# Transformer blocks with memory, sparse, stick-breaking and forgetting attention

A Trainium2 kernel in Tile, and a series of changes to it. Each change is traced through the code, then its result is given.

The kernel runs a chain of FFN, memory, sparse, stick-breaking and forgetting-attention blocks over 512 tokens, with most fp32 matmul operands split into a high and a low part for TensorE. In `forget`, projections are cut into jobs whose steps a generator hands out through `feed` and `pace`, between the score, transpose and output matmuls of sixteen attention units. `pinned` passes each of these matmuls to `keep_in_program_order`, so TensorE takes them in the order of the code. After `self.tags = ("d",)`, job sums go through the two "d" banks of PSUM, and ScalarE or VectorE evacuates them into "x" tiles (five slots), `V` tiles (two slots) or `px` tiles (two slots). `forget_out` runs one iteration after its unit, multiplies the turned probabilities by `V[t // 2]` and writes the head pair `m[t]`, which the `w_fo` jobs and `project` read.

## The inputs

The reference program's inputs, by name, type and shape:

~~~text
x: float32 [1, 512, 1024]
mem: float32 [1, 256, 1024]
ffn1_norm_g: float32 [1, 1024]
ffn1_w_in: float32 [1, 1024, 5632]
ffn1_w_out: float32 [1, 2816, 1024]
mix_norm_g: float32 [1, 1024]
w_in: float32 [1, 1024, 9776]
q_norm_g: float32 [1, 64]
k_norm_g: float32 [1, 64]
cmp_pe_k: float32 [1, 32, 64]
cmp_w1_k: float32 [1, 2048, 256]
cmp_w2_k: float32 [1, 256, 64]
cmp_pe_v: float32 [1, 32, 64]
cmp_w1_v: float32 [1, 2048, 256]
cmp_w2_v: float32 [1, 256, 64]
conv_w: float32 [1, 3, 1024]
conv_b: float32 [1, 1024]
mem_norm_g: float32 [1, 1024]
w_mem_kv: float32 [1, 1024, 2048]
mem_q_norm_g: float32 [1, 256]
mem_k_norm_g: float32 [1, 256]
w_out: float32 [1, 1024, 1024]
ffn2_norm_g: float32 [1, 1024]
ffn2_w_in: float32 [1, 1024, 5632]
ffn2_w_out: float32 [1, 2816, 1024]
rel_bias: float32 [32, 16]
p_2: float32 [2, 1, 512, 256]
attn_norm_g_2: float32 [2, 1024]
sb_w_qkv_2: float32 [1, 1024, 3072]
sb_w_o_2: float32 [1, 1024, 1024]
shared_norm_g_2: float32 [1024]
shared_w_kvf_2: float32 [1024, 2064]
shared_b_f_2: float32 [16]
shared_k_norm_g_2: float32 [64]
fox_w_q_2: float32 [1, 1024, 1024]
fox_q_norm_g_2: float32 [1, 64]
fox_w_o_2: float32 [1, 1024, 1024]
ffn_norm_g_2: float32 [2, 1024]
ffn_w_gu_2: float32 [2, 1024, 5632]
ffn_w_d_2: float32 [2, 2816, 1024]
ple_norm_g_2: float32 [2, 1024]
ple_w_gate_2: float32 [2, 1024, 1024]
ple_w_proj_2: float32 [2, 256, 1024]
~~~

## The kernel

This version passes the check below. Parts that the changes do not touch are left out, as marked.

~~~python
import math
from contextlib import ExitStack
import numpy as np
import concourse.bass as bass
import concourse.tile as tile
from concourse import mybir
F32 = mybir.dt.float32
F32R = mybir.dt.float32r
BF16 = mybir.dt.bfloat16
AF = mybir.ActivationFunctionType
ALU = mybir.AluOpType
AX = mybir.AxisListType.X
P = 128
S = 512
D = 1024
KC = D // P
NT = S // P
FF = 2816
FC = FF // P
HD = 64
EPS = 1e-6
NEG = -1e30
CH = 1024
NM = 256
LV = 1040
LU = 384
EDGE = 24
def _stat(w):
    k, n = w.shape
    return w.reshape(k // P, P, n // P, P).transpose(2, 1, 0, 3)
def _mov(w):
    k, n = w.shape
    return w.reshape(2, 4, P, n // 256, 256).transpose(3, 0, 2, 1, 4)
def _padcols(w, n):
    return np.pad(w, ((0, 0), (0, n - w.shape[1])))
def _pcol(v):
    return v.reshape(-1, P).T
def _rep(v, n):
    return np.tile(v, n).reshape(-1, 1)
_COLS = [
# ... lines 41 to 45 left out
_OFF = {}
# ... lines 47 to 50 left out
NCOLS = _n
NSQ = 5
# ... lines 53 to 71 left out
def _pack(i):
# ... lines 73 to 94 left out
    a["w_c2"] = np.stack([np.tile(i[f"cmp_w2_{t}"][0].reshape(2, P, 64).transpose(1, 0, 2), (1, 1, 2)) for t in "kv"])
# ... lines 96 to 106 left out
    a["w_fq"] = _stat(i["fox_w_q_2"][0])
    a["w_fo"] = _stat(i["fox_w_o_2"][0])
    for l in range(2):
        a[f"w_pg{l}"] = _stat(i["ple_w_gate_2"][l])
# ... lines 111 to 119 left out
    cw = i["conv_w"][0]
    vals = {
        "g_ffn1": _pcol(i["ffn1_norm_g"][0]), "g_mix": _pcol(i["mix_norm_g"][0]), "g_mem": _pcol(i["mem_norm_g"][0]),
        "g_ffn2": _pcol(i["ffn2_norm_g"][0]), "g_at0": _pcol(an[0]), "g_ff0": _pcol(fn[0]), "g_pl0": _pcol(pn[0]),
        "g_sh": _pcol(i["shared_norm_g_2"]), "g_at1": _pcol(an[1]), "g_ff1": _pcol(fn[1]), "g_pl1": _pcol(pn[1]),
        "cw0": _pcol(cw[0]), "cw1": _pcol(cw[1]), "cw2": _pcol(cw[2]), "cb": _pcol(i["conv_b"][0]),
        "qg": _rep(i["q_norm_g"][0], 2), "kg": _rep(i["k_norm_g"][0], 2),
        "mqg": _pcol(i["mem_q_norm_g"][0]), "mkg": _pcol(i["mem_k_norm_g"][0]),
        "fqg": _rep(i["fox_q_norm_g_2"][0], 2), "fkg": _rep(i["shared_k_norm_g_2"], 2), "bf": bf,
        "pek": pe["k"], "pev": pe["v"], "valid": (p >= 31).astype(np.float32), "sel64": s64, "sel256": s256,
    }
    a["cols"] = np.concatenate([vals[n] for n, _ in _COLS], 1)
    return {n: np.ascontiguousarray(v, dtype=np.float32) for n, v in a.items()}
class Net:
    def __init__(self, ctx, tc, a, out):
        self.tc, self.nc, self.a, self.out = tc, tc.nc, a, out
        self.uid = self.turn = 0
        self.due, self.rest = [], []
        self.jobs, self.steps, self.pinned = None, 0, False
        self.tags = self.TAGS = ("d", "s", "t", "o")
        self.edge = ctx.enter_context(tc.tile_pool(name="edge", bufs=1, side="right"))
        self.edge.tile([P, EDGE], F32, name="edge", tag="edge")
        self.sb = ctx.enter_context(tc.tile_pool(name="sb", bufs=1))
        self.wp = ctx.enter_context(tc.tile_pool(name="wp", bufs=3))
        self.ps = ctx.enter_context(tc.tile_pool(name="ps", bufs=2, space=bass.MemoryType.PSUM))
        self.dr = ctx.enter_context(tc.tile_pool(name="dr", bufs=1, space=bass.MemoryType.DRAM))
    def t(self, pool, cols, tag, bufs=None, dt=F32, parts=P):
        self.uid += 1
        w = cols if pool is self.ps else -(-cols // 128) * 128 if dt == BF16 else -(-cols // 64) * 64
        x = pool.tile([parts, w], dt, name=f"{tag}_{self.uid}", tag=tag, bufs=bufs)
        return x if w == cols else x[:, :cols]
    def bank(self, tag):
        return self.t(self.ps, S, tag)
    def mm(self, out, lhs, rhs, **kw):
        i = self.nc.tensor.matmul(out, lhs, rhs, **kw)
        if self.pinned:
            self.tc.keep_in_program_order(i)
    def tr(self, out, src):
        i = self.nc.tensor.transpose(out, src, self.ident)
        if self.pinned:
            self.tc.keep_in_program_order(i)
    def dbank(self):
        self.turn += 1
        return self.bank(self.tags[self.turn % len(self.tags)])
    def split(self, h, lo, src, scale=None, on="act", lon="dve"):
        nc = self.nc
        if on == "act":
            nc.scalar.activation(h, src, AF.Copy, scale=1.0 if scale is None else scale)
        elif on == "pool":
            nc.gpsimd.tensor_scalar(h, src, 1.0 if scale is None else scale, 1.0, op0=ALU.mult, op1=ALU.mult)
        elif scale is None:
            nc.vector.tensor_copy(h, src)
        else:
            nc.vector.tensor_scalar(h, src, scale, None, op0=ALU.mult)
        hb = h.bitcast(F32)
        eng = nc.vector if lon == "dve" else nc.gpsimd
        if scale is None:
            eng.tensor_tensor(lo, src, hb, op=ALU.subtract)
        else:
            nc.vector.scalar_tensor_tensor(lo, src, scale, hb, op0=ALU.mult, op1=ALU.subtract)
    def weights(self, src, cols=CH, gain=None):
        nc = self.nc
        raw = self.t(self.wp, CH, "raw")
        nc.sync.dma_start(raw[:, :cols], src)
        if gain is not None:
            n = cols // gain.shape[1]
            v = raw[:, :cols].rearrange("p (k n) -> p k n", n=n)
# ... lines 187 to 190 left out
        return h, lo
    def mm3(self, out, lh, ll, rh, rl, first, last):
        mm = self.mm
        mm(out, lh, rh, start=first, stop=False)
        mm(out, lh, rl, start=False, stop=False)
        mm(out, ll, rh, start=False, stop=last)
    def dense(self, ps, src, acts, gain=None, n=S, first=None):
        k = len(acts)
        for k0 in range(0, k, 8):
            k1 = min(k, k0 + 8)
            h, lo = first or self.weights(src[:, k0:k1].rearrange("p k n -> p (k n)"), (k1 - k0) * P, gain)
            for c in range(k0, k1):
                w = slice((c - k0) * P, (c - k0 + 1) * P)
                self.mm3(ps[:, :n], h[:, w], lo[:, w], acts[c][0][:, :n], acts[c][1][:, :n], c == 0, c == k - 1)
        self.finish()
    def dense_tok(self, src, acts, tiles, evac, gain=None):
        ws = [self.weights(src[h].rearrange("p k n -> p (k n)"), CH, None if gain is None else gain[:, 4 * h : 4 * h + 4])
              for h in range(2)]
        for i in range(tiles):
            ps = self.dbank()
            for c in range(KC):
                h, lo = ws[c // 4]
                w = slice((c % 4) * 256, (c % 4) * 256 + 256)
                q = slice(i * P, (i + 1) * P)
                xh, xl = acts[c]
                self.mm3(ps[:, :256], xh[:, q], xl[:, q], h[:, w], lo[:, w], c == 0, c == KC - 1)
            evac(i, ps)
    def job(self, src, acts, post, gain=None, ahead=None):
        k = len(acts)
        def fetch():
            return self.weights(src.rearrange("p k n -> p (k n)"), k * P, gain), ahead and ahead()
        def steps(got):
            (h, lo), more = got
            ps = self.dbank()
            for c in range(k):
                w = slice(c * P, c * P + P)
                self.mm3(ps, h[:, w], lo[:, w], acts[c][0], acts[c][1], c == 0, c == k - 1)
                if c == k - 1:
                    self.finish()
                    post(ps, more) if ahead else post(ps)
                yield
        return fetch, steps
    def job_tok(self, src, acts, tiles, evac, gain=None):
        def fetch():
            return [self.weights(src[h].rearrange("p k n -> p (k n)"), CH, None if gain is None else gain[:, 4 * h : 4 * h + 4])
                    for h in range(2)]
        def steps(ws):
            for i in range(tiles):
                ps = self.dbank()
                q = slice(i * P, (i + 1) * P)
                for c in range(KC):
                    h, lo = ws[c // 4]
                    w = slice((c % 4) * 256, (c % 4) * 256 + 256)
                    self.mm3(ps[:, :256], acts[c][0][:, q], acts[c][1][:, q], h[:, w], lo[:, w], c == 0, c == KC - 1)
                    if c == KC - 1:
                        evac(i, ps)
                    if c % 2:
                        yield
        return fetch, steps
    def begin(self, jobs):
        def run():
            got = jobs[0][0]()
            for n, (_, steps) in enumerate(jobs):
                now, got = got, jobs[n + 1][0]() if n + 1 < len(jobs) else None
                yield from steps(now)
        self.jobs, self.steps = run(), 0
    def feed(self, n):
        for _ in range(n):
            if self.jobs is None:
                return
            try:
                next(self.jobs)
                self.steps += 1
            except StopIteration:
                self.jobs = None
    def pace(self, upto):
        self.feed(max(0, int(upto) - self.steps))
    def log_exp_tables(self):
        self.tc.keep_in_program_order(self.nc.scalar.preload_act_table_set("natural_log_exp_and_others"))
    def rstd(self, out, ss, n, rows=P):
        nc = self.nc
        r = self.t(self.sb, S, "nrr")[:rows, :n]
        t = self.t(self.sb, S, "nrq", 2)[:rows, :n]
        nc.scalar.activation(r, ss, AF.Ln, bias=self.eps[:rows])
        nc.scalar.activation(r, r, AF.Exp, scale=-0.5)
        nc.vector.scalar_tensor_tensor(t, r, -0.5, r, op0=ALU.mult, op1=ALU.mult)
        nc.vector.scalar_tensor_tensor(t, ss, EPS, t, op0=ALU.add, op1=ALU.mult)
        nc.vector.scalar_tensor_tensor(out, t, 1.5, r, op0=ALU.add, op1=ALU.mult)
    def col(self, name):
        o, w = _OFF[name]
        return self.cols[:, o : o + w]
    def fold(self, xs, gname, acts, rB, n=S):
        acc = self.t(self.sb, S, "nra")[:, :n]
        for c in range(KC):
            self.fold_one(xs[c], gname, c, acts, acc, n)
        self.fold_end(acc, rB, n)
    def fold_one(self, x, gname, c, acts, acc, n=S):
        nc = self.nc
        g = None if gname is None else self.col(gname)[:, c : c + 1]
        self.split(acts[c][0][:, :n], acts[c][1][:, :n], x, g)
        if c == 0:
            nc.scalar.activation(acc, x, AF.Square)
        else:
            sq = self.t(self.sb, S, "nrq", 2)[:, :n]
            nc.scalar.activation(sq, x, AF.Square)
            nc.vector.tensor_tensor(acc, acc, sq, op=ALU.add)
    def fold_end(self, acc, rB, n=S):
        nc = self.nc
        def due():
            ss = self.bank("s")[:, :n]
            nc.tensor.matmul(ss, self.ones_d, acc, start=True, stop=True)
            self.rstd(rB, ss, n)
        self.due.append(due)
    def finish(self, todo=None):
        todo = self.due if todo is None else todo
        while todo:
            todo.pop(0)()
    def head_stats(self, tiles, sel, group, n=S, pool=None, tag="s", fill=0):
        nc = self.nc
        ss = self.bank(tag)[:16, :n]
        parts = []
        for k in range(len(tiles) + 1):
            if k < len(tiles):
                sq = self.t(self.sb, S, "nra")[:, :n]
                sh = self.t(self.sb, S, "nrq", 2, F32R)[:, :n]
                sl = self.t(self.sb, S, ("nrv", "nrr")[k % 2], dt=F32R)[:, :n]
                nc.scalar.activation(sq, tiles[k], AF.Square)
                self.split(sh, sl, sq)
                parts.append((sh, sl))
            if fill and k == 0:
                continue
            for j in ([k - 1] if fill else [k] if k < len(tiles) else []):
                self.feed(fill)
                r = 2 * j if group == 1 else j // 2
                for z, y in enumerate(parts[j]):
                    self.mm(ss, sel[:, 16 - r : 32 - r], y, start=j == 0 and z == 0, stop=j == len(tiles) - 1 and z == 1)
        r = self.t(self.sb, S, "nra")[:16, :n]
        self.rstd(r, ss, n, rows=16)
        both = self.t(pool or self.sb, S, "hr", dt=F32R)[:, :n]
        nc.gpsimd.memset(both.bitcast(F32), 0.0)
        self.split(both[:16], both[32:48], r, on="dve")
        return both
    def head_norm(self, x, k, group, stats, gcol, n=S, tag="s"):
        nc = self.nc
        if group == 1:
            sel = self.sel_r[:, k * P : (k + 1) * P]
        else:
            sel = self.sel_r[:, 64 * (k // 2) : 64 * (k // 2) + 1].to_broadcast([P, P])
        b = self.bank(tag)[:, :n]
        self.mm(b, sel, stats, start=True, stop=True)
        nc.vector.scalar_tensor_tensor(x, x, gcol, b, op0=ALU.mult, op1=ALU.mult)
    def halves(self, pool, x, scale):
        h, lo = self.pair(pool, "hv", bufs=self.hv)
        self.split(h, lo, x, scale)
        return h, lo
    def stacked(self, pool, x, tag, scale=None, bufs=None):
        nc = self.nc
        h, lo = self.halves(pool, x, scale)
        out = []
        for b in range(2):
            z = self.t(pool, S, f"{tag}s{b}", bufs, F32R)
            own, other = slice(64 * b, 64 * b + 64), slice(64 - 64 * b, 128 - 64 * b)
            nc.sync.dma_start(z[own].bitcast(F32), h[own].bitcast(F32))
            nc.sync.dma_start(z[other].bitcast(F32), lo[own].bitcast(F32))
            out.append(z)
        return out
    def zeroed(self, pool, tag, bufs=1):
        out = []
        for k in range(bufs):
            zs = [self.t(pool, S, f"{tag}l{k}{b}", dt=F32R) for b in range(2)]
            for b, z in enumerate(zs):
                self.nc.gpsimd.memset(z[64 - 64 * b : 128 - 64 * b].bitcast(F32), 0.0)
            out.append(zs)
        return out
    def doubled(self, pool, x, tag, los, scale=None, bufs=None):
        nc = self.nc
        h, lo = self.halves(pool, x, scale)
        out = []
        for b in range(2):
            z = self.t(pool, S, f"{tag}d{b}", bufs, F32R)
            own, other = slice(64 * b, 64 * b + 64), slice(64 - 64 * b, 128 - 64 * b)
            nc.sync.dma_start(z[own].bitcast(F32), h[own].bitcast(F32))
            nc.sync.dma_start(z[other].bitcast(F32), h[own].bitcast(F32))
            nc.sync.dma_start(los[b][own].bitcast(F32), lo[own].bitcast(F32))
            out.append((z, los[b]))
        return out
    def scores(self, out, b, st, dbl, sc, dc, swap, first, last):
        mm = self.mm
        x, (y, lo) = st[b], dbl[b]
        if swap:
            mm(out, y[:, dc], x[:, sc], start=first, stop=False)
            mm(out, lo[:, dc], x[:, sc], start=False, stop=last)
        else:
            mm(out, x[:, sc], y[:, dc], start=first, stop=False)
            mm(out, x[:, sc], lo[:, dc], start=False, stop=last)
    def fold_halves(self, po, dst, half):
        h = slice(64 * half, 64 * half + 64)
        self.nc.scalar.activation(dst[h], po[64:], AF.Copy)
        self.nc.vector.tensor_tensor(dst[h], po[:64], dst[h], op=ALU.add)
    def pair(self, pool, tag, cols=S, bufs=None):
        return self.t(pool, cols, tag + "h", bufs, F32R), self.t(pool, cols, tag + "l", bufs, F32R)
    def pool(self, name, side="left"):
        return self.tc.tile_pool(name=name, bufs=1, side=side, reuse_waits="tile")
    def load_x(self, pool):
        xs = []
        for c in range(KC):
            x = self.t(pool, S, f"x{c}")
            self.nc.sync.dma_start(x, self.xd[c * P : (c + 1) * P, :])
            xs.append(x)
        return xs
    def store_x(self, xs):
        for c in range(KC):
            self.nc.sync.dma_start(self.xd[c * P : (c + 1) * P, :], xs[c])
    def ffn(self, name, xs, half, gname):
# ... lines 405 to 407 left out
        with self.pool("ff" + name, "right") as pool:
            u = []
            for j in range(FC):
                pa, pb = self.dbank(), self.dbank()
                self.dense(pa, wi[j, 0], self.h)
                self.dense(pb, wi[j, 1], self.h)
                ta = self.t(pool, S, "ta", 2)
                nc.vector.tensor_tensor(ta, pa, self.rB, op=ALU.mult)
# ... lines 416 to 420 left out
            acc = self.t(self.sb, S, "nra")
            for n in range(KC):
                ps = self.dbank()
                self.dense(ps, wo[n], u)
                t = self.t(pool, S, "ta", 2)
                nc.vector.scalar_tensor_tensor(t, ps, half, self.rB, op0=ALU.mult, op1=ALU.mult)
                nc.vector.tensor_tensor(xs[n], xs[n], t, op=ALU.add)
                self.fold_one(xs[n], gname, n, self.h, acc)
            self.fold_end(acc, self.rB)
    def ple(self, l, xs, last):
        nc, tc = self.nc, self.tc
        with self.pool(f"ple{l}", "right") as pool:
# ... lines 433 to 457 left out
    def setup(self):
# ... lines 459 to 469 left out
        dram = lambda name, *shape: self.dr.tile(list(shape), F32, name=name)
# ... lines 471 to 511 left out
    def transpose_rows(self, dst, src, n=S):
        nc = self.nc
        ps = self.bank("t")
        for i in range(n // P):
            self.tr(ps[:, i * P : (i + 1) * P], src[:, i * P : (i + 1) * P])
        nc.vector.tensor_copy(dst, ps.rearrange("p (i c) -> p i c", c=P)[:, : n // P, 0])
    def softmax_rows(self, pool, src, n, bias, st, i, tag, bufs):
        nc = self.nc
        m, stat = st[:, NT + i : NT + i + 1], st[:, i : i + 1]
        p = self.t(pool, n, tag, bufs)
        if bias is None:
            nc.vector.tensor_reduce(m, src, axis=AX, op=ALU.min)
            nc.scalar.activation(p, src, AF.Exp, bias=m, scale=-1.0, accum_out=stat)
        else:
            nc.vector.tensor_tensor_reduce(
                out=p, in0=src, in1=bias, op0=ALU.add, op1=ALU.min, scale=1.0, scalar=3e38, accum_out=m)
            nc.scalar.activation(p, p, AF.Exp, bias=m, scale=-1.0, accum_out=stat)
        return p
# ... lines 530 to 563 left out
                def evac(i, ps, cb=cb):
                    c = slice(cb * 256, cb * 256 + 256)
                    v = self.t(pool, 256, "vm", 4)
                    nc.scalar.activation(v, ps[:, :256], AF.Copy, scale=rt[:, i : i + 1])
                    nc.sync.dma_start(self.vmd[i, :, c], v)
# ... lines 569 to 586 left out
            def gates(m):
                gs = []
                for n in (2 * m, 2 * m + 1):
                    g = self.t(pool, S, "mg", 4)
                    pg = self.dbank()
                    self.dense(pg, self.a["w_mg"][2, n], self.h)
                    nc.vector.tensor_tensor(g, pg, self.rB, op=ALU.mult)
                    nc.scalar.activation(g, g, AF.Tanh, scale=0.5)
                    gs.append(g)
                return gs
# ... lines 597 to 651 left out
        def gate_in(pc):
            v["u"] = u = self.t(pool, S, "cv", 4)
            nc.vector.tensor_tensor(u, pc, self.rB, op=ALU.mult)
            nc.gpsimd.tensor_tensor(u, u, self.rB, op=ALU.mult)
        def taps(px):
            u = v["u"]
            nc.vector.tensor_tensor(u, px, u, op=ALU.mult)
            v["y"] = y = self.t(pool, S, "cv", 4)
            w = [self.col(f"cw{j}")[:, n : n + 1] for j in range(3)]
            nc.scalar.activation(y, u, AF.Identity, bias=self.col("cb")[:, n : n + 1], scale=w[2])
            nc.vector.scalar_tensor_tensor(y[:, 1:], u[:, : S - 1], w[1], y[:, 1:], op0=ALU.mult, op1=ALU.add)
            nc.vector.scalar_tensor_tensor(y[:, 2:], u[:, : S - 2], w[0], y[:, 2:], op0=ALU.mult, op1=ALU.add)
            nc.gpsimd.tensor_tensor(y, y, self.rB, op=ALU.mult)
        def gate_out(pb):
            nc.vector.tensor_tensor(v["y"], pb, v["y"], op=ALU.mult)
        def merged(pg):
            y = v["y"]
            cm = self.t(pool, S, "cv", 4)
            nc.sync.dma_start(cm, self.cmd[n * P : (n + 1) * P, :])
            g = self.t(pool, S, "cv", 4)
            nc.vector.tensor_tensor(g, pg, self.rB, op=ALU.mult)
            nc.scalar.activation(g, g, AF.Tanh, scale=0.5)
            nc.vector.scalar_tensor_tensor(y, g, 1.0, y, op0=ALU.add, op1=ALU.mult)
            nc.gpsimd.tensor_tensor(y, y, cm, op=ALU.add)
            nc.sync.dma_start(self.cmd[n * P : (n + 1) * P, :], y)
# ... lines 677 to 694 left out
    def compress_flat(self, pool, tn, xs):
        nc = self.nc
        pe = self.col("pe" + tn)
        ph = self.bank("o")[:, :256]
        def rows(k):
            fl = self.t(pool, S, "cv", 4)
            fv = fl.rearrange("p (k g c) -> p k g c", g=4, c=32)
# ... lines 702 to 734 left out
    def compress_keys(self, pool, xs):
        nc = self.nc
        pt, (w2h, w2l) = yield from self.compress_flat(pool, "k", xs)
        hh, hl = self.pair(pool, "pc0", 256)
        self.split(hh, hl, pt)
        pk = self.bank("s")[:, :P]
        for c in range(2):
# ... lines 742 to 749 left out
    def compress_values(self, pool, xs):
        nc = self.nc
        pt, (w2h, w2l) = yield from self.compress_flat(pool, "v", xs)
        pv = self.bank("s")[:, :256]
        for g in range(4):
            hh, hl = self.pair(pool, "pc1", 256)
            hv, lv = (z.rearrange("p (c r k) -> p c r k", c=2, r=4) for z in (hh, hl))
            for c in range(2):
                s = pt[:, c * P + 32 * g : c * P + 32 * g + 32].unsqueeze(1).to_broadcast([P, 4, 32])
                nc.vector.tensor_copy(hv[:, c], s)
                nc.vector.tensor_tensor(lv[:, c], s, hv[:, c].bitcast(F32), op=ALU.subtract)
# ... lines 761 to 766 left out
            rr = slice(32 * r, 32 * r + 32)
            vc = self.t(pool, S, f"vc{r}", dt=F32R)
            nc.gpsimd.memset(vc.bitcast(F32), 0.0)
            vv = vc.rearrange("p (g z d) -> p g z d", z=2, d=64)
            self.split(vv[rr, :, 0], vv[rr, :, 1], pv[rr].rearrange("p (g d) -> p g d", d=64))
            self.vc.append(vc)
    PT0 = (0, 512, 1024, 896)
    def unit_scores(self, pool, b, q, k, bias, mask=None):
        st = self.t(pool, 2 * NT, "st", 4)
        pr = []
        both = self.bank("s")
        for tiles in ((0, 1), (2,), (3,)):
            if tiles == (3,):
                self.feed(2 if mask is None else 3)
            sc = {i: both[:, 256 * i : 256 * i + 256] if i < 2 else self.bank("s") for i in tiles}
            for i in tiles:
                w = max((i + 1) * P, 256)
                qi = slice(i * P, (i + 1) * P)
                self.scores(sc[i][:, :w], b, q, k, qi, slice(0, w), False, True, mask is None)
                if mask is not None:
                    self.mm(sc[i][:, qi], self.ident_b, mask, start=False, stop=True)
            for i in tiles:
                n = (i + 1) * P
                pr.append(self.softmax_rows(pool, sc[i][:, :n], n, bias(n), st, i, f"pr{i}", 2))
        return pr, st[:, :NT]
    def unit_scale(self, pr, st):
        for i in range(NT):
            self.nc.gpsimd.tensor_scalar(pr[i], pr[i], st[:, i : i + 1], 1.0, op0=ALU.mult, op1=ALU.mult)
    def unit_turn(self, pool, pr):
        ph, pl = self.pair(pool, "pt", 1280, 1)
        for tiles, c0, n in (((0,), 0, 512), ((1, 3), 512, 512), ((2,), 1024, 256)):
            tp = self.bank("s" if tiles == (2,) else "t")
            for j in tiles:
                for i in range(j, NT):
                    d = self.PT0[j] - c0 + (i - j) * P
                    self.tr(tp[:, d : d + P], pr[i][:, j * P : (j + 1) * P])
            self.split(ph[:, c0 : c0 + n], pl[:, c0 : c0 + n], tp[:, :n])
        return ph, pl
    def unit_out(self, po, v, pt, first, last):
        ph, pl = pt
        for j in (0, 1, 3, 2):
            n = S - j * P
            c = slice(self.PT0[j], self.PT0[j] + n)
            self.mm(po[:, j * P :], v(j), pl[:, c], start=first and j == 0, stop=False)
            self.mm(po[:, j * P :], v(j), ph[:, c], start=False, stop=last and j == 2)
    def nsa(self):
        nc, tc = self.nc, self.tc
        self.hv = 1
        with self.pool("nsa", "right") as pool:
# ... lines 816 to 820 left out
            V = self.t(pool, NT * 1024, "V", dt=F32R).rearrange("p (i g z d) -> p i g z d", g=8, z=2, d=64)
            def values(cb):
                def evac(i, ps):
                    g = slice(4 * cb, 4 * cb + 4)
                    self.split(V[:, i, g, 0], V[:, i, g, 1], ps[:, :256].rearrange("p (g d) -> p g d", d=64), rT[:, i : i + 1])
                return self.job_tok(self.a["w_v"][cb], self.h, NT, evac)
            G = self.t(pool, NT * 48, "G").rearrange("p (i c) -> p i c", c=48)
            def gates(pg):
                gt = self.t(pool, S, "cv", 4)
                nc.vector.tensor_tensor(gt, pg, self.rB, op=ALU.mult)
                nc.scalar.activation(gt, gt, AF.Tanh, scale=0.5)
                nc.vector.tensor_scalar(gt, gt, 0.5, 0.5, op0=ALU.mult, op1=ALU.add)
                tp = self.bank("t")
                for i in range(NT):
                    self.tr(tp[:, i * P : (i + 1) * P], gt[:, i * P : (i + 1) * P])
                nc.vector.tensor_copy(G, tp.rearrange("p (i c) -> p i c", c=P)[:, :, :48])
                nc.vector.tensor_scalar(G[:, 0, :16], G[:, 0, :16], self.col("valid"), None, op0=ALU.mult)
# ... lines 838 to 841 left out
            def key(j):
                def post(ps):
                    k = self.t(pool, S, f"kx{j}") if j % 2 else self.t(pool, S, "pr3", 2)
                    nc.vector.tensor_tensor(k, ps, self.rB, op=ALU.mult)
                    ks.append(k)
                return self.job(self.a["w_kv"][4 + j], self.h, post)
            los = [self.zeroed(pool, f"k{br}")[0] for br in range(2)]
            def keys(a, br):
                return self.doubled(pool, ks[2 * br + a], f"k{br}", los[br])
            raw = {0: [], 1: []}
            def query(a, r):
                def post(ps):
                    q = self.t(pool, S, f"qx{r}")
                    nc.vector.tensor_tensor(q, ps, self.rB, op=ALU.mult)
                    raw[a].append(q)
                return self.job(self.a["w_q"][4 * a + r], self.h, post)
            qn = {}
            def normed(a, r, st):
                self.head_norm(raw[a][r], r, 1, st, self.col("qg"))
                qn[a, r] = self.stacked(pool, raw[a][r], f"q{(4 * a + r) % 5}", -0.125)
# ... lines 862 to 945 left out
            self.pinned = False
    def nsa_out(self, pool, V, pc, pt, a, r, b, br):
        g = 2 * a + b
        hd = 4 * g + r
# ... lines 950 to 960 left out
    def nsa_cmp(self, pool, a, b, qn, kc, G, pc, tag="cp"):
# ... lines 962 to 992 left out
        nc.vector.tensor_tensor(zv, zv, G[:, :, 4 * g : 4 * g + 4], op=ALU.mult)
        nc.gpsimd.tensor_tensor(pv, pv, z.unsqueeze(2).to_broadcast([P, 16, 32]), op=ALU.mult)
        yield
        tq = self.bank("t")
# ... lines 997 to 1000 left out
    def nsa_bias(self, pool, hd):
        nc = self.nc
        tb = self.t(pool, S, "tb", 2)
        for q in range(0, P, 32):
            src = bass.AP(self.lu.tensor, self.lu.offset + hd * 32 * LU + 127 - q, [[LU - 1, 32], [1, 256]])
            nc.sync.dma_start(tb[q : q + 32, 256:], src)
        src = bass.AP(self.lv.tensor, self.lv.offset + hd * 8 * LV + LV - 256, [[0, P], [1, 256]])
        nc.sync.dma_start(tb[:, :256], src)
        return tb
    def merge(self):
        nc, tc = self.nc, self.tc
        with self.pool("mrg", "left") as pool:
            self.tags = self.TAGS
            m = []
            for n in range(KC):
                c = slice(n * P, (n + 1) * P)
                o, cm = self.t(pool, S, "mo", 3), self.t(pool, S, "mc", 3)
                nc.sync.dma_start(o, self.od[c, :])
                nc.sync.dma_start(cm, self.cmd[c, :])
                pg = self.dbank()
                self.dense(pg, self.a["w_mg"][0, n], self.h)
                g = self.t(pool, S, "mg", 3)
                nc.vector.tensor_tensor(g, pg, self.rB, op=ALU.mult)
                nc.scalar.activation(g, g, AF.Tanh, scale=0.5)
                nc.vector.scalar_tensor_tensor(o, g, 1.0, o, op0=ALU.add, op1=ALU.mult)
                nc.gpsimd.tensor_tensor(o, o, cm, op=ALU.add)
                hl = self.pair(pool, f"m{n}")
                self.split(hl[0], hl[1], o, 0.5)
                m.append(hl)
            self.project(pool, self.a["w_o"], m, 0, "g_ffn2")
    def project(self, pool, w, m, k0, gname, xtag="xt", bufs=2):
        nc = self.nc
        if gname:
            acc = self.t(self.sb, S, "nra")
        for n in range(KC):
            x = self.t(pool, S, xtag, bufs)
            c = slice(n * P, (n + 1) * P)
            nc.sync.dma_start(x, self.xd[c, :])
            ps = self.dbank()
            self.dense(ps, w[n][:, k0 : k0 + len(m)], m)
            nc.vector.tensor_tensor(x, ps, x, op=ALU.add)
            if gname:
                self.fold_one(x, gname, n, self.h, acc)
            nc.sync.dma_start(self.xd[c, :], x)
        if gname:
            self.fold_end(acc, self.rB)
    def values(self, pool, w, rT, V, u, gain=None, bufs=2):
        def evac(i, ps):
            if i == 0:
                V[u] = self.t(pool, NT * S, "V", bufs, F32R).rearrange("p (i g z d) -> p i g z d", g=4, z=2, d=64)
            z = V[u]
            self.split(z[:, i, :, 0], z[:, i, :, 1], ps[:, :256].rearrange("p (g d) -> p g d", d=64), rT[:, i : i + 1])
        return self.job_tok(w, self.h, NT, evac, gain)
    def run_job(self, job):
        for _ in job[1](job[0]()):
            pass
    def stick(self):
        nc, tc = self.nc, self.tc
        self.log_exp_tables()
        self.hv = 2
        with self.pool("sbk", "left") as pool:
# ... lines 1062 to 1064 left out
            def lead(t):
                qk = []
                for w in ("w_sq", "w_sk"):
                    ps = self.dbank()
                    self.dense(ps, self.a[w][t], self.h)
                    x = self.t(pool, S, "qk", 2)
                    nc.vector.tensor_tensor(x, ps, self.rB, op=ALU.mult)
                    qk.append(x)
                if t == 0:
                    self.transpose_rows(rT, self.rB)
                if t % 2 == 0:
                    self.run_job(self.values(pool, self.a["w_sv"][t // 2], rT, V, t // 2))
                return self.doubled(pool, qk[0], "q", los[t % 2], 0.125, 2), self.stacked(pool, qk[1], "k", None, 2)
            ahead = [lead(0)]
            self.tags = ("d",)
            for t in range(KC):
                if t + 1 < KC:
                    ahead.append(lead(t + 1))
                q, k = ahead.pop(0)
# ... lines 1084 to 1092 left out
    def stick_heads(self, pool, q, k, V, o):
        nc = self.nc
        mm = nc.tensor.matmul
        sps = {}
        po = [self.bank("o") for b in range(2)]
        for j in range(NT - 1, -1, -1):
            for b in range(2):
                self.stick_unit(pool, j, b, q, k, V[b], po[b], sps)
        for b in range(2):
            self.fold_halves(po[b], o, b)
    def stick_unit(self, pool, j, b, q, k, V, po, sps):
# ... lines 1104 to 1123 left out
        for jj in range(NT - 1, j, -1):
            yh, yl, wj = sps[jj, b]
            for y in (yh, yl):
                mm(z[:, w - wj :], self.none_r, y, start=False, stop=False, skip_group_check=True)
        mm(z, self.ntri_r, sh, start=False, stop=False, skip_group_check=True)
        mm(z, self.ntri_r, sl, start=False, stop=True, skip_group_check=True)
        nc.scalar.activation(e, zz, AF.Exp)
        ph, pl = (y[:, :w] for y in self.pair(pool, "w", S, 4)) if j else (sh, sl)
        if off:
            for y in (ph, pl):
                nc.gpsimd.memset(y[:, :off].bitcast(F32), 0.0)
        self.split(ph[:, off:], pl[:, off:], e, on="dve")
        v = V[:, j].rearrange("p z d -> p (z d)")
        mm(po[:, S - w :], v, pl, start=j == NT - 1, stop=False, skip_group_check=True)
        mm(po[:, S - w :], v, ph, start=False, stop=j == 0, skip_group_check=True)
    def forget(self):
        nc, tc = self.nc, self.tc
        gs, ga = self.col("g_sh"), self.col("g_at1")
        self.log_exp_tables()
        with self.pool("fox", "left") as pool:
# ... lines 1144 to 1147 left out
            def lead(u):
                xs[u] = []
                def post(ps):
                    x = self.t(pool, S, "x", 5)
                    nc.vector.tensor_tensor(x, ps, self.rB, op=ALU.mult)
                    xs[u].append(x)
                jobs = []
                for t in (2 * u, 2 * u + 1):
                    jobs += [self.job(self.a["w_fk"][t], self.h, post, gs), self.job(self.a["w_fq"][t], self.h, post, ga)]
                return jobs + [self.values(pool, self.a["w_fv"][u], rT, V, u, gs)]
            def norm(t, st):
                z = 2 * (t % 2)
                for j, gc in ((z, "fkg"), (z + 1, "fqg")):
                    self.head_norm(xs[t // 2][j], j, 1, st, self.col(gc))
                    self.feed(2)
                return (self.doubled(pool, xs[t // 2][z], "k", los[t % 2], None, 2),
                        self.stacked(pool, xs[t // 2][z + 1], "q", -0.125, 2))
            def half(n):
                c = slice(n * P, (n + 1) * P)
                def fetch():
                    x = self.t(pool, S, "px", 2)
                    nc.sync.dma_start(x, self.xd[c, :])
                    return x
                def post(ps, x):
                    nc.vector.tensor_tensor(x, ps, x, op=ALU.add)
                    nc.sync.dma_start(self.xd[c, :], x)
                return self.job(self.a["w_fo"][n][:, :4], m, post, None, fetch)
            for t in range(KC):
                m.append(self.pair(pool, f"m{t}"))
            m, later = m[:4], m[4:]
            jobs = lead(0) + lead(1) + lead(2) + lead(3) + [half(n) for n in range(KC)]
            self.begin(jobs)
            self.feed(16)
            ps = self.dbank()
            self.dense(ps, self.a["w_ff"][0], self.h, gs)
            y, e = self.t(self.sb, S, "nrv")[:16], self.t(self.sb, S, "nrr")[:16]
            nc.vector.tensor_tensor(y, ps[:16], self.rB[:16], op=ALU.mult)
            nc.vector.tensor_scalar(y, y, self.col("bf")[:16], None, op0=ALU.add)
            nc.scalar.activation(e, y, AF.Abs)
            nc.scalar.activation(e, e, AF.Exp, scale=-1.0)
            nc.scalar.activation(e, e, AF.Ln, bias=1.0)
            nc.vector.scalar_tensor_tensor(y, y, 0.0, e, op0=ALU.min, op1=ALU.subtract)
            on = self.t(self.sb, S, "nrq", 2)[:16]
            nc.vector.memset(on, 1.0)
            nc.vector.tensor_tensor_scan(e, on, y, 0.0, op0=ALU.mult, op1=ALU.add)
            nc.sync.dma_start(self.fd, e)
            self.transpose_rows(rT, self.rB)
            self.feed(16)
            self.tags = ("d",)
            self.pinned = True
            st = self.head_stats(xs[0], self.sel64, 1, pool=pool, tag="o", fill=3)
            self.feed(8)
            kq = {0: norm(0, st)}
            self.feed(2)
            kq[1] = norm(1, st)
            self.feed(3)
            base = self.steps
            rows = None
            fb = self.forget_bias(pool, 0)
            for u in range(17):
                t, b = u // 2, u % 2
                upto = base + (176 - base) * (u + 1) / 10 if u < 10 else 176 + 46 * (u - 9) / 7
                if u < 16:
                    pr, st = self.unit_scores(pool, b, kq[t][1], kq[t][0], lambda n: fb[:, :n], self.mask_fx)
                    nc.vector.reciprocal(st, st)
                    self.unit_scale(pr, st)
                    if u < 15:
                        fb = self.forget_bias(pool, u + 1)
                self.feed(4)
                if rows:
                    pt = self.unit_turn(pool, rows[0])
                    self.feed(1)
                if u % 4 == 1 and u < 13:
                    self.pace(48 * (u // 4 + 1) + 32)
                    hst = self.head_stats(xs[u // 4 + 1], self.sel64, 1, pool=pool, tag="o", fill=2)
                elif u % 4 in (2, 3) and u < 12:
                    n = 2 * (u // 4) + u % 4
                    kq[n] = norm(n, hst)
                    self.pace(upto)
                else:
                    self.pace(max(upto, self.steps + 2))
                if rows:
                    self.forget_out(pool, m + later, V, pt, *rows[1:])
                rows = (pr, t, b)
            self.feed(999)
            self.pinned = False
            self.tags = self.TAGS
            self.project(pool, self.a["w_fo"], later, 4, "g_ff1", "x", 5)
    def forget_out(self, pool, m, V, pt, t, b):
        po = self.bank("o")
        self.unit_out(po, lambda j: V[t // 2][:, j, 2 * (t % 2) + b].rearrange("p z d -> p (z d)"), pt, True, True)
        if b == 0:
            self.on = self.t(pool, S, "on", 2)
        self.fold_halves(po, self.on, b)
        if b == 1:
            self.split(m[t][0], m[t][1], self.on)
    def forget_bias(self, pool, hd):
        fb = self.t(pool, S, "fb", 2)
        self.nc.sync.dma_start(fb, bass.AP(self.fd.tensor, self.fd.offset + hd * S, [[0, P], [1, S]]))
        return fb
    def run(self):
        nc, tc = self.nc, self.tc
        self.setup()
        with self.pool("x1") as xp:
            self.mem_kv()
            xs = []
            for c in range(KC):
                x = self.t(xp, S, f"x{c}")
                nc.sync.dma_start(x, self.a["xT"][c * P : (c + 1) * P, :])
                xs.append(x)
            self.fold(xs, "g_ffn1", self.h, self.rB)
            self.ffn("f1", xs, 0.5, "g_mix")
            self.store_x(xs)
        self.memory()
        self.nsa()
        self.merge()
        with self.pool("x2", "right") as xp:
            xs = self.load_x(xp)
            self.ffn("f2", xs, 0.5, "g_at0")
            self.store_x(xs)
        self.stick()
        with self.pool("x3", "right") as xp:
            xs = self.load_x(xp)
            self.ffn("f3", xs, 1.0, "g_pl0")
            self.ple(0, xs, False)
            self.fold(xs, None, self.h, self.rB)
            self.store_x(xs)
        self.forget()
        with self.pool("x4", "right") as xp:
            xs = self.load_x(xp)
            self.ffn("f4", xs, 1.0, "g_pl1")
            self.ple(1, xs, True)
def build(nc, arrays):
    aps = {n: nc.dram_tensor(f"in_{n}_dram", v.shape, F32, kind="ExternalInput").ap() for n, v in arrays.items()}
    out = nc.dram_tensor("out_0_dram", (D, S), F32, kind="ExternalOutput").ap()
    with tile.TileContext(nc) as tc, ExitStack() as ctx:
        Net(ctx, tc, aps, out).run()
def kernel(**inputs):
    import concourse.bacc as bacc
    from concourse.bass_utils import run_bass_kernel_spmd
    arrays = _pack({n: np.asarray(v) for n, v in inputs.items()})
    nc = bacc.Bacc("TRN2", target_bir_lowering=False, num_devices=1, dynamic_dma_scratch_size=1024)
    build(nc, arrays)
    r = run_bass_kernel_spmd(nc, [{f"in_{n}_dram": v for n, v in arrays.items()}], core_ids=[0])
    return np.ascontiguousarray(r.results[0]["out_0_dram"].T).reshape(1, S, D)
~~~

## The check

Each version is built for the chip and then run in the instruction-level simulator with its race detector on. The run must end, and the outputs must be finite and agree with the reference within bounds. A version can fail by a data race (a PSUM bank conflict among them), a semaphore race, a deadlock, NaN or inf, wrong values, a read of memory that it has not written, or a refusal by the build. The simulator fills memory that was never written with NaN and refuses most reads of bytes that still belong to an earlier tile. Tile gives a tile its slot at its first write; tiles of one tag take their slots in the order in which the code first writes them, while other ready work may be reordered; a deadlock over slots is found when the kernel is built.

## Change 1, to the kernel above

~~~diff
--- before.py
+++ after.py
@@ -135,7 +135,7 @@
         self.tc, self.nc, self.a, self.out = tc, tc.nc, a, out
         self.uid = self.turn = 0
         self.due, self.rest = [], []
-        self.jobs, self.steps, self.pinned = None, 0, False
+        self.jobs, self.steps, self.pinned, self.limit = None, 0, False, None
         self.tags = self.TAGS = ("d", "s", "t", "o")
         self.edge = ctx.enter_context(tc.tile_pool(name="edge", bufs=1, side="right"))
         self.edge.tile([P, EDGE], F32, name="edge", tag="edge")
@@ -256,7 +256,7 @@
         self.jobs, self.steps = run(), 0
     def feed(self, n):
         for _ in range(n):
-            if self.jobs is None:
+            if self.jobs is None or self.steps == self.limit:
                 return
             try:
                 next(self.jobs)
@@ -374,15 +374,15 @@
             nc.sync.dma_start(los[b][own].bitcast(F32), lo[own].bitcast(F32))
             out.append((z, los[b]))
         return out
-    def scores(self, out, b, st, dbl, sc, dc, swap, first, last):
+    def scores(self, out, b, st, dbl, sc, dc, swap, first, last, **kw):
         mm = self.mm
         x, (y, lo) = st[b], dbl[b]
         if swap:
             mm(out, y[:, dc], x[:, sc], start=first, stop=False)
             mm(out, lo[:, dc], x[:, sc], start=False, stop=last)
         else:
-            mm(out, x[:, sc], y[:, dc], start=first, stop=False)
-            mm(out, x[:, sc], lo[:, dc], start=False, stop=last)
+            mm(out, x[:, sc], y[:, dc], start=first, stop=False, **kw)
+            mm(out, x[:, sc], lo[:, dc], start=False, stop=last, **kw)
     def fold_halves(self, po, dst, half):
         h = slice(64 * half, 64 * half + 64)
         self.nc.scalar.activation(dst[h], po[64:], AF.Copy)
@@ -782,9 +782,13 @@
             for i in tiles:
                 w = max((i + 1) * P, 256)
                 qi = slice(i * P, (i + 1) * P)
-                self.scores(sc[i][:, :w], b, q, k, qi, slice(0, w), False, True, mask is None)
-                if mask is not None:
+                joint = mask is not None and i < 2
+                self.scores(sc[i][:, :w], b, q, k, qi, slice(0, w), False, not joint or i == 0, mask is None, skip_group_check=joint)
+                if mask is not None and i > 1:
                     self.mm(sc[i][:, qi], self.ident_b, mask, start=False, stop=True)
+            if mask is not None and tiles[0] == 0:
+                diag = both.rearrange("p (a n) -> p a n", n=P)[:, 0::3]
+                self.mm(diag, self.ident_b, mask.unsqueeze(1).to_broadcast([P, 2, P]), start=False, stop=True, skip_group_check=True)
             for i in tiles:
                 n = (i + 1) * P
                 pr.append(self.softmax_rows(pool, sc[i][:, :n], n, bias(n), st, i, f"pr{i}", 2))
@@ -1037,7 +1041,9 @@
             c = slice(n * P, (n + 1) * P)
             nc.sync.dma_start(x, self.xd[c, :])
             ps = self.dbank()
-            self.dense(ps, w[n][:, k0 : k0 + len(m)], m)
+            k = k0 if isinstance(k0, int) else k0[n]
+            z = m[k - KC :] if k else m
+            self.dense(ps, w[n][:, k : k + len(z)], z)
             nc.vector.tensor_tensor(x, ps, x, op=ALU.add)
             if gname:
                 self.fold_one(x, gname, n, self.h, acc)
@@ -1171,10 +1177,10 @@
                 def post(ps, x):
                     nc.vector.tensor_tensor(x, ps, x, op=ALU.add)
                     nc.sync.dma_start(self.xd[c, :], x)
-                return self.job(self.a["w_fo"][n][:, :4], m, post, None, fetch)
+                k = 4 if n < 4 else 6
+                return self.job(self.a["w_fo"][n][:, :k], m[:k], post, None, fetch)
             for t in range(KC):
                 m.append(self.pair(pool, f"m{t}"))
-            m, later = m[:4], m[4:]
             jobs = lead(0) + lead(1) + lead(2) + lead(3) + [half(n) for n in range(KC)]
             self.begin(jobs)
             self.feed(16)
@@ -1201,12 +1207,13 @@
             self.feed(2)
             kq[1] = norm(1, st)
             self.feed(3)
-            base = self.steps
+            base, total = self.steps, 48 * 4 + 4 * 4 + 4 * 6
+            self.limit = 48 * 4 + 4 * 4
             rows = None
             fb = self.forget_bias(pool, 0)
             for u in range(17):
                 t, b = u // 2, u % 2
-                upto = base + (176 - base) * (u + 1) / 10 if u < 10 else 176 + 46 * (u - 9) / 7
+                upto = base + (176 - base) * (u + 1) / 10 if u < 10 else 176 + (total - 176) * (u - 9) / 7
                 if u < 16:
                     pr, st = self.unit_scores(pool, b, kq[t][1], kq[t][0], lambda n: fb[:, :n], self.mask_fx)
                     nc.vector.reciprocal(st, st)
@@ -1227,12 +1234,14 @@
                 else:
                     self.pace(max(upto, self.steps + 2))
                 if rows:
-                    self.forget_out(pool, m + later, V, pt, *rows[1:])
+                    self.forget_out(pool, m, V, pt, *rows[1:])
+                if u == 12:
+                    self.limit = None
                 rows = (pr, t, b)
             self.feed(999)
             self.pinned = False
             self.tags = self.TAGS
-            self.project(pool, self.a["w_fo"], later, 4, "g_ff1", "x", 5)
+            self.project(pool, self.a["w_fo"], m, [4] * 4 + [6] * 4, "g_ff1", "x", 5)
     def forget_out(self, pool, m, V, pt, t, b):
         po = self.bank("o")
         self.unit_out(po, lambda j: V[t // 2][:, j, 2 * (t % 2) + b].rearrange("p z d -> p (z d)"), pt, True, True)
~~~

The change gives the first four in-loop `w_fo` jobs four head pairs and the last four six, capped by `self.limit`, and masks the diagonals of score tiles 0 and 1 with one matmul. Two things are to be checked: whether every six-pair job reads `m[4]` and `m[5]` only after `forget_out` has written them, and whether `both` keeps tile 0's sums when tile 1 starts without `start=True`.

Each `lead` holds 4·8 + 16 = 48 job steps, so the four take 192 and `half(0)` to `half(3)` run to 208. `feed` returns when `self.steps == self.limit`, so it stops at 208, before `half(4)` issues a matmul. `forget_out` splits into `m[t]` when `b == 1`, one iteration after the unit: `m[3]` in iteration 8, `m[4]` in 10, `m[5]` in 12. Iteration 9 ends at step 192, so four-pair jobs follow `m[3]`. `self.limit = None` stands after the call in iteration 12, so six-pair jobs follow `m[5]`. `project` takes the rest, `m[-4:]` or `m[-2:]`.

Tile 0 fills columns 0 to 255 of `both`, tile 1 columns 256 to 511 of the same bank. Tile 0's start clears all 512 columns; tile 1's first matmul overwrites only its own half. `diag` then adds the mask to columns 0 to 127 and 384 to 511, all set.

Verdict: it passes the check.

Result: the version passed the check.

## Change 2, to the kernel above

~~~diff
--- before.py
+++ after.py
@@ -1223,9 +1223,7 @@
                 elif u % 4 in (2, 3) and u < 12:
                     n = 2 * (u // 4) + u % 4
                     kq[n] = norm(n, hst)
-                    self.pace(upto)
-                else:
-                    self.pace(max(upto, self.steps + 2))
+                self.pace(max(upto, self.steps + 2))
                 if rows:
                     self.forget_out(pool, m + later, V, pt, *rows[1:])
                 rows = (pr, t, b)
~~~

The change makes every unit of the `forget` loop end its feeding with `self.pace(max(upto, self.steps + 2))`, including the `head_stats` and `norm` units. Two things are to be checked: whether each new "x" tile's write can get its slot from a tile `norm` has finished reading, and whether no job matmul ahead of `forget_out` needs a "d" bank whose evacuation awaits the `V` slot that `forget_out` releases.

A unit with `rows` feeds 3 + 4 + 1 = 8 steps, `norm` 4, the in-loop `head_stats` 8, and the new line adds 2. From `base` = 65, iterations 0 to 7 end at steps 76, 94, 108, 122, 132, 150, 164 and 178. "x" has five slots, so tile n takes the slot of tile n − 5. The closest writes are tiles 13 and 15, at steps 160 and 176, inside `norm(4)` and `norm(5)`. Steps 161 and 162 use the other "d" bank, and each `norm` then frees tile 8 or 10 through `doubled`. This place holds.

The fourth `values` job fills one "d" bank in steps 177 to 180 and the second in 181 to 184. Both wait for `split` into `V[3]`. The two `V` slots hold `V[2]` and `V[1]`, and `V[1]` is last read by `unit_out` for `t` = 3, `b` = 1, in iteration 8's `forget_out`. That iteration reaches step 181 in `unit_scores` and 185 in `self.feed(4)`. Step 185 needs a third "d" bank, and `pinned` keeps it ahead of that `unit_out`. Bank waits for `V[3]`, `V[3]` for `unit_out`, `unit_out` for the bank: a deadlock.

Verdict: it deadlocks.

Result: the version deadlocked.

~~~text
DeadlockException: Deadlock detected!
Tile px_3771_20523 (needed by I-20524, InstDMACopy from kernel.py::1169) is waiting for a slot of tag 'px' of pool 'fox' (bufs=2); all of that tag's slots are held by px_3719_20233, px_3754_20466.
Tile nrq_3774_20535 (needed by I-20538, InstActivation from kernel.py::167) is waiting for a slot of tag 'nrq' of pool 'sb' (bufs=2); all of that tag's slots are held by nrq_3763_20506, nrq_3766_20512.
Tile wh_3752_20462 (needed by I-20464, InstActivation from kernel.py::167) is waiting for a slot of tag 'wh' of pool 'wp' (bufs=3); all of that tag's slots are held by wh_3694_20140, wh_3697_20147, wh_3717_20229.
Tile nra_3776_20550 (needed by I-20553, InstActivation from kernel.py::317) is waiting for a slot of tag 'nra' of pool 'sb' (bufs=1); all of that tag's slots are held by nra_3773_20534.
[cut]
~~~

## Change 3, to the kernel above

~~~diff
--- before.py
+++ after.py
@@ -1196,11 +1196,11 @@
             self.tags = ("d",)
             self.pinned = True
             st = self.head_stats(xs[0], self.sel64, 1, pool=pool, tag="o", fill=3)
+            self.feed(9)
+            kq = {0: norm(0, st)}
+            self.feed(4)
+            kq[1] = norm(1, st)
             self.feed(8)
-            kq = {0: norm(0, st)}
-            self.feed(2)
-            kq[1] = norm(1, st)
-            self.feed(3)
             base = self.steps
             rows = None
             fb = self.forget_bias(pool, 0)
~~~

The change raises the three `feed` counts around the first two `norm` calls in `forget` from 8, 2 and 3 to 9, 4 and 8, which also raises `base`. Two things are to be checked: whether the evacuations into `V[2]` and `V[3]` leave a "d" bank for every job matmul issued before `forget_out` last reads `V[0]` and `V[1]`, and whether `norm` frees "x" slots in time for `post`.

Two `feed(16)`, 12 steps in `head_stats`, then 9 + 4 + 4 + 4 + 8 give `base` = 73. A unit with `rows` feeds 3 + 4 + 1 = 8, `head_stats` 8 and `norm` 4; iterations 4 and 8 add 2. Iterations 0 to 8 end at steps 83, 99, 111, 123, 133, 149, 161, 173 and 183. `V[2]` is first written at step 132 and `V[3]` at 180, when tile 0 of each `values` job is summed. Tiles 0 and 1 hold both "d" banks until those writes, and tile 2 asks for a bank at steps 137 and 185. `forget_out` last reads `V[0]` after step 133 and `V[1]` after step 183. Both reads precede the request, so the `V` slot frees and the banks drain.

"x" has five slots, so tile n takes the slot of tile n − 5. Tile 13, at step 160, falls inside `norm(4)`, after both `head_norm` calls; step 161 uses the other bank, and `doubled` then frees tile 8. Every other write follows the `norm` that reads tile n − 5: tile 9, at 112, follows `norm(2)`, and tile 15, at 176, follows `norm(5)`.

Verdict: it passes the check.

Result: the version passed the check.

## Change 4, on top of change 3

~~~diff
--- before.py
+++ after.py
@@ -1223,9 +1223,7 @@
                 elif u % 4 in (2, 3) and u < 12:
                     n = 2 * (u // 4) + u % 4
                     kq[n] = norm(n, hst)
-                    self.pace(upto)
-                else:
-                    self.pace(max(upto, self.steps + 2))
+                self.pace(max(upto, self.steps + 2))
                 if rows:
                     self.forget_out(pool, m + later, V, pt, *rows[1:])
                 rows = (pr, t, b)
~~~

The change applies `self.pace(max(upto, self.steps + 2))` in every unit of the `forget` loop, on top of the larger `feed` counts before it. Two things are to be checked: whether the job matmuls issued before `forget_out` last reads `V[0]` can all get "d" banks while `V[2]` awaits its slot, and whether "x" tiles written by `post` reuse only slots that `norm` can release.

`base` is 73 here. A unit with `rows` feeds 3 + 4 + 1 = 8 steps, `head_stats` 8, `norm` 4, and every such unit now adds 2, so iterations 0 to 3 end at steps 83, 101, 115 and 129. The third `values` job sums tile 0 in steps 129 to 132 and tile 1 in 133 to 136, which takes both "d" banks. Both banks wait for `split` into `V[2]`. The two `V` slots hold `V[0]` and `V[1]`, and `V[0]` is last read by `unit_out` for `t` = 1, `b` = 1, in iteration 4's `forget_out`.

Iteration 4 reaches step 132 in `unit_scores`, 136 in `self.feed(4)` and 137 in `self.feed(1)` after `unit_turn`. Step 137 is tile 2's first matmul and needs a third "d" bank, while `pinned` keeps it ahead of that `unit_out`. The bank waits for `V[2]`, `V[2]` for `V[0]`'s slot, that slot for `unit_out`, and `unit_out` for step 137.

The "x" slots are not at fault: tile 9, at step 112 inside `norm(2)`, takes tile 4's slot, which that `norm` frees through `doubled` after step 113 on the other bank. The circle over "d" and `V` is a deadlock.

Verdict: it deadlocks.

Result: the version deadlocked.

~~~text
DeadlockException: Deadlock detected!
Tile px_3756_20475 (needed by I-20476, InstDMACopy from kernel.py::1169) is waiting for a slot of tag 'px' of pool 'fox' (bufs=2); all of that tag's slots are held by px_3704_20184, px_3744_20418.
Tile nrq_3637_19885 (needed by I-19888, InstActivation from kernel.py::167) is waiting for a slot of tag 'nrq' of pool 'sb' (bufs=2); all of that tag's slots are held by nrq_3631_19865, nrq_3634_19871.
Tile hr_3797_20632 (needed by I-20633, InstMemset from kernel.py::330) is waiting for a slot of tag 'hr' of pool 'fox' (bufs=1); all of that tag's slots are held by hr_3650_19938.
Tile wh_3621_19828 (needed by I-19830, InstActivation from kernel.py::167) is waiting for a slot of tag 'wh' of pool 'wp' (bufs=3); all of that tag's slots are held by wh_3564_19506, wh_3567_19513, wh_3587_19596.
[cut]
~~~
